# A change to a kernel

A Trainium2 kernel in Tile. Each change is traced through the code before it is run; then its result is given, and at the end why.

## The inputs

From the reference program:

~~~python
D_MODEL = 1024
BATCH = 1
SEQ = 512
DEPTH = 1
N_META = 16
EPS = 1e-6
NEG_INF = -1e30
MLA_HEADS = 16
Q_RANK = 256
KV_RANK = 128
NOPE_DIM = 64
ROPE_DIM = 32
V_DIM = 64
ROPE_THETA = 10000.0
Q_BLOCK = 128
SSM_HEADS = 16
SSM_HEAD_DIM = 64
D_INNER = SSM_HEADS * SSM_HEAD_DIM
SSM_GROUPS = 2
HEADS_PER_GROUP = SSM_HEADS // SSM_GROUPS
D_STATE = 64
CONV_WIDTH = 4
CONV_DIM = D_INNER + 2 * SSM_GROUPS * D_STATE
CHUNK = 128
N_EXPERT_GROUPS = 4
EXPERTS_PER_GROUP = 8
N_EXPERTS = N_EXPERT_GROUPS * EXPERTS_PER_GROUP
TOP_K = 2
D_EXPERT = 256
PROJ_SIZES = (Q_RANK, KV_RANK, ROPE_DIM, D_INNER, CONV_DIM, SSM_HEADS, D_MODEL, D_MODEL)
D_IN_PROJ = Q_RANK + KV_RANK + ROPE_DIM + D_INNER + CONV_DIM + SSM_HEADS + 2 * D_MODEL
kernel_name = "hybrid_mla_ssd_gated_hmoe"
~~~

The reference program's inputs, by name, type and shape:

~~~text
x: float32 [1, 512, 1024]
meta_tokens: float32 [16, 1024]
norm_mix: float32 [1, 1024]
w_in: float32 [1, 1024, 4784]
mla_q_norm: float32 [1, 256]
mla_w_uq: float32 [1, 256, 1536]
mla_kv_norm: float32 [1, 128]
mla_w_ukv: float32 [1, 128, 2048]
ssm_conv_w: float32 [1, 4, 1280]
ssm_conv_b: float32 [1, 1280]
ssm_dt_bias: float32 [1, 16]
ssm_a_log: float32 [1, 16]
ssm_d_skip: float32 [1, 16]
ssm_norm: float32 [1, 1024]
w_branch_attn: float32 [1, 1024, 1024]
w_branch_ssm: float32 [1, 1024, 1024]
w_out: float32 [1, 1024, 1024]
norm_ffn: float32 [1, 1024]
moe_w_group: float32 [1, 1024, 4]
moe_b_group: float32 [1, 4]
moe_w_expert: float32 [1, 1024, 32]
moe_b_expert: float32 [1, 32]
moe_w_gate: float32 [1, 32, 1024, 256]
moe_w_up: float32 [1, 32, 1024, 256]
moe_w_down: float32 [1, 32, 256, 1024]
norm_final: float32 [1024]
~~~

## The kernel

This version passes the check below. Parts that the changes do not touch are left out, as marked.

~~~python
from contextlib import ExitStack, contextmanager
import numpy as np
import concourse.bass as bass
import concourse.tile as tile
from concourse import mybir
from concourse._compat import with_exitstack
F32 = mybir.dt.float32
F32R = mybir.dt.float32r
BF16 = mybir.dt.bfloat16
I32 = mybir.dt.int32
U32 = mybir.dt.uint32
AF = mybir.ActivationFunctionType
ALU = mybir.AluOpType
AX = mybir.AxisListType
PSUM = bass.MemoryType.PSUM
T = 512
NM = 16
L = T + NM
D = 1024
KD = 8
H = 16
NE = 32
# ... lines 23 to 30 left out
NR_ = 8
# ... lines 32 to 42 left out
CAP = 64
GCAP = 256
# ... lines 45 to 52 left out
CST = {}
# ... lines 54 to 56 left out
    CST[_n] = (_o, _o + _w)
    _o += _w
NCST = _o
# ... lines 60 to 62 left out
def hybrid_layer(ctx: ExitStack, tc, A, out):
    nc = tc.nc
    act, dve, pool, pe = nc.scalar, nc.vector, nc.gpsimd, nc.tensor
    cp = ctx.enter_context(tc.tile_pool(name="cp", bufs=1))
    sm = ctx.enter_context(tc.tile_pool(name="sm", bufs=2))
    big = ctx.enter_context(tc.tile_pool(name="big", bufs=1))
    front = ctx.enter_context(ExitStack())
    gr = front.enter_context(tc.tile_pool(name="gr", bufs=NR_))
    gp = front.enter_context(tc.tile_pool(name="gp", bufs=NG))
# ... lines 72 to 78 left out
    psp = ctx.enter_context(tc.tile_pool(name="psp", bufs=8, space=PSUM))
    drp = ctx.enter_context(tc.tile_pool(name="drp", bufs=1, space=bass.MemoryType.DRAM))
    @contextmanager
    def in_order(*engines):
# ... lines 83 to 86 left out
        for i in traced[n:]:
            if any(i.engine == e.engine for e in engines):
                k = str(i.engine)
                if k in prev:
                    tc.add_manual_dep(i, prev[k], mybir.DependencyInfo(mybir.DependencyClass.NoSync,
                                                                       mybir.DependencyReason.DATA), reason="in_order")
                prev[k] = i.name
    def ps(name):
        return psp.tile([128, 512], F32, tag="ps", name=name)
# ... lines 96 to 100 left out
    def gt(name, dt=F32, n=L, p=gp):
        return p.tile([128, GW], dt, tag="g", name=name)[:, :n]
    def glist(name, cnt, dt=F32, n=L, p=gp):
        return [gt(f"{name}{i}", dt, n, p) for i in range(cnt)]
    pv = cp.tile([128, NPV], F32, name="pv")
    cst = cp.tile([128, NCST], F32, name="cst")
# ... lines 107 to 114 left out
    ident, tri, mask_s, ones = (cs(n) for n in ("ident", "tri", "mask_s", "ones"))
    mhalf = cp.tile([128, 4], F32, name="mhalf")
    dve.memset(mhalf, -0.5)
    one1 = cp.tile([1, 4], F32, name="one1")
    dve.memset(one1, 1.0)
    act.activation(one1[0:1, 0:1], one1[0:1, 0:1], AF.Square)
# ... lines 121 to 125 left out
    nc.scalar.dma_start(cst[:, :128], A["cst"][:, :128])
    for hh in range(2):
# ... lines 128 to 137 left out
    ic = cs("ic")
    trib, onesb = cp.tile([128, 128], BF16, name="trib"), cp.tile([128, 128], BF16, name="onesb")
    identb, maskb = cp.tile([128, 128], BF16, name="identb"), cp.tile([128, 128], BF16, name="maskb")
    def rstd_small(dst, ssum, n, p=128, w=1):
        t = sm.tile([128, 4], F32, tag="rs", name="rs", bufs=4)
        dve.tensor_scalar(t[:p, :w], ssum, 1.0 / n, EPS, op0=ALU.mult, op1=ALU.add)
        pool.tensor_tensor(dst, t[:p, :w], mhalf[:p, :w], op=ALU.pow)
    def split_into(h, l, src):
        act.activation(h, src, AF.Copy)
        dve.tensor_sub(l, src, h.bitcast(F32))
    uh, ul = btile("uh", F32R), btile("ul", F32R)
    ssq = sm.tile([128, 16], F32, tag="ssq", name="ssq", bufs=1)
    rst = sm.tile([128, 8], F32, tag="rst", name="rst", bufs=1)
    def u_rstd(i):
        p = 128 if i < 4 else NM
        junk = gq.tile([128, 2 * GW], BF16, tag="g", name="junk")[:p, :D]
        if i < 4:
            act.activation(junk, xin[:, i], AF.Square, accum_out=ssq[:, i:i + 1])
        else:
            for hh in range(2):
                act.activation(junk[:, :T], xt[i][hh][:p], AF.Square, accum_out=ssq[:p, i + hh:i + hh + 1])
            dve.tensor_add(ssq[:p, i:i + 1], ssq[:p, i:i + 1], ssq[:p, i + 1:i + 2])
        rstd_small(rst[:p, i:i + 1], ssq[:p, i:i + 1], D, p)
# ... lines 161 to 167 left out
    def u_turn(i, hh):
# ... lines 169 to 171 left out
        if (i, hh) in gained:
            act.activation(xx, xx, AF.Copy, scale=r)
# ... lines 174 to 176 left out
        for k in range(4):
            pe.transpose(pt[:, k], xx[:, k * 128:(k + 1) * 128], ident[:p, :p])
# ... lines 179 to 188 left out
    def split_w(src, name, k, eng=dve):
# ... lines 190 to 193 left out
        act.activation(r[0], src, AF.Copy)
# ... lines 195 to 224 left out
    def rms_feat(srcs, rngs, n, tag, nf=(0, 0)):
        sqs = []
        for kk, parts in enumerate(srcs):
            sq = gt("sq" + tag)
            for p_, (n0, n1) in zip(parts, rngs):
                act.activation(sq[:, n0:n1], p_, AF.Square)
# ... lines 231 to 240 left out
        pp, pb = ps("rs" + tag), [ps("rb" + tag) for _ in range((len(blocks) + 3) // 4)]
        for b, (t0, t1) in enumerate(blocks):
            for kk, sq in enumerate(sqs):
                pe.matmul(pp[:t1 - t0, b:b + 1], sq[:, t0:t1], ones[:, 0:1], start=(kk == 0), stop=(kk == len(sqs) - 1),
                          skip_group_check=True)
        m, rs = (sm.tile([128, 8], F32, tag="rf" + x, name="rf" + x, bufs=2) for x in "ms")
        full = sum(t1 - t0 == 128 for t0, t1 in blocks)
        for c0, c1, p in ((0, full, 128), (full, len(blocks), NM)):
            if c1 > c0:
                dve.tensor_scalar(m[:p, c0:c1], pp[:p, c0:c1], 1.0 / n, EPS, op0=ALU.mult, op1=ALU.add)
                pool.tensor_tensor(rs[:p, c0:c1], m[:p, c0:c1], mhalf[:p, :c1 - c0], op=ALU.pow)
        if nf[1]:
            filler(nf[1])
        r = gt("rinv" + tag)
        for b, (t0, t1) in enumerate(blocks):
            p = t1 - t0
            pe.matmul(pb[b // 4][:, (b % 4) * 128:(b % 4) * 128 + p], rs[:p, b:b + 1].to_broadcast([p, 128]),
                      ident[:p, :p], start=True, stop=True)
        for i, x in enumerate(pb):
            t0 = n0 + i * 512
            act.activation(r[:, t0:min(t0 + 512, n1)], x[:, :min(512, n1 - t0)], AF.Copy)
# ... lines 262 to 268 left out
    with in_order(act, dve, pool, pe, nc.sync):
# ... lines 270 to 296 left out
        nc.sync.dma_start(cst[:, 128:], A["cst"][:, 128:])
# ... lines 298 to 310 left out
    for d_, s_ in ((trib, cs("before")), (onesb, ones), (identb, ident), (maskb, mask_s)):
# ... lines 312 to 314 left out
    cwh = cp.tile([128, 50], F32, name="cwh")
    tc.keep_in_program_order(dve.tensor_scalar(cwh, pv[:, cw0:cw0 + 50], 0.5, None, op0=ALU.mult))
    xs = btile("xs", tag="v")
    bT = gt("bT")
    cd = glist("cd", 2, n=T)
    def conv_tile(j):
        pj = first[1] if j == 8 else proj_full(3 + j if j < 8 else j - 7, f"xbc{j}")
        xp = gt("xp", n=3 + L)
        acc = gt("cacc")
        pool.memset(xp[:, :3], 0.0)
        for p_, (n0, n1) in zip(pj, HALF):
            act.activation(xp[:, 3 + n0:3 + n1], p_, AF.Copy)
        act.activation(acc, xp[:, 3:], AF.Identity, scale=cwh[:, j * 4 + 3:j * 4 + 4], bias=cwh[:, 40 + j:41 + j])
# ... lines 328 to 342 left out
    dtr, krp = gt("dtr"), gt("krp")
    rope_k = gt("rope_k")
# ... lines 345 to 348 left out
    kro = gt("kro")
# ... lines 350 to 353 left out
    id16 = cst[64:80, CST["ident"][0] + 64:CST["ident"][0] + 80]
# ... lines 355 to 365 left out
    act.activation(aa, aa, AF.Exp, scale=-1.0)
# ... lines 367 to 380 left out
    dve.scalar_tensor_tensor(av, dtT, -1.0, nA[:, None, :].to_broadcast([128, 5, H]), op0=ALU.mult, op1=ALU.mult)
# ... lines 382 to 384 left out
    pe.matmul(pac[:, :64], tri, av[:, :4].rearrange("p c h -> p (c h)"), start=True, stop=True)
    pe.matmul(pac[:, 64:128], ones, av[:, :4].rearrange("p c h -> p (c h)"), start=True, stop=True)
    pe.matmul(pac[:NM, 128:144], tri[:NM, :NM], av[:NM, 4], start=True, stop=True)
# ... lines 388 to 398 left out
    pe.transpose(pat[:64, :128], acs[:, :4].rearrange("p c h -> p (c h)"), ident)
# ... lines 400 to 406 left out
    def latent_kv(_):
        p_ckv = proj_full(11, "ckv")
        r = rms_feat([p_ckv], HALF, 128, "kv", (1, 1))
        ckvn = gt("ckvn")
# ... lines 411 to 413 left out
    def latent_q(k):
        lat[k] = proj_x(12 + k, f"cq{k}")
        if k:
            r = rms_feat([[lat[0]], [lat[1]]], [(0, T)], 256, "q", (1, 1))
            for k in range(2):
                cqn = gt("cqn", n=T)
                dve.scalar_tensor_tensor(cqn, lat[k], pvs("g_q", k), r[:, :T], op0=ALU.mult, op1=ALU.mult)
                split_into(cqh[k], cql[k], cqn)
    ckh, ckl = gt("ckh", F32R), gt("ckl", F32R)
# ... lines 423 to 427 left out
    def gate_z(j):
        pz = proj_x(14 + j, f"z{j}")
        tz = gt("tz", n=T, p=gr)
        act.activation(tz, pz, AF.Tanh, scale=0.5)
        dve.scalar_tensor_tensor(tz, tz, 1.0, pz, op0=ALU.add, op1=ALU.mult)
        sz.append(tz)
    def gate_attn(j):
        pg = proj_x(30 + j, f"ga{j}")
        act.activation(ga[j], pg, AF.Tanh, scale=0.5)
    sg = []
    def gate_ssm(j):
        pg = proj_x(22 + j, f"gs{j}")
        sg.append(gt("sg", n=T))
        return act.activation(sg[j], pg, AF.Tanh, scale=0.5)
# ... lines 442 to 447 left out
    def ssd_a(c):
# ... lines 449 to 464 left out
        for hh in range(2):
            px = ps("px")
            for j in range(4):
                pe.transpose(px[:n, j * 128:(j + 1) * 128], xs[:, hh * 4 + j, t0:t0 + n], ident)
            hs = slice(hh * 8, hh * 8 + 8)
            xv = xdt[hh][:n].rearrange("s j (e p) -> s (j e) p", e=2)
            dve.tensor_mul(xv, px[:n].rearrange("s (e p) -> s e p", p=64),
                           dtT[:n, c, hs][:, :, None].to_broadcast([n, 8, 64]))
            if c != 3:
                pool.tensor_tensor(xdd[hh][:n].rearrange("s j (e p) -> s (j e) p", e=2), xv,
                                   dec[:n, c, hs][:, :, None].to_broadcast([n, 8, 64]), op=ALU.mult)
        if c != 3:
            pb = ps("pb")
            pe.transpose(pb[:n, :128], bT[:, t0:t0 + n], ident)
            act.activation(bdup[:n], pb[:n, :128].rearrange("s (g n) -> s g n", g=2)[:, :, None, :]
                           .to_broadcast([n, 2, 2, 64]), AF.Copy)
        if c != 4:
            eal = sx.tile([128, 2, 4], F32, tag="eal", name="eal", bufs=2)
            for g in range(2):
                act.activation(ce[g], ce[g], AF.Exp)
                dve.tensor_copy(eal[:, g], ce[g][:, :, 127])
                pool.tensor_tensor(ce[g], ce[g], cd[g][:, c * 128:(c + 1) * 128][:, None, :].to_broadcast([128, 4, 128]),
                                   op=ALU.mult)
            cbm = sx.tile([128, 2, 128], F32, tag="cbm", name="cbm", bufs=2)
            for g in range(2):
# ... lines 490 to 492 left out
                dve.tensor_mul(cbm[:, g], pcb[:, :128], tri)
            for i in range(4):
# ... lines 495 to 498 left out
                dve.tensor_mul(lm[i], lm[i], cbm[:, i // 2][:, None, :].to_broadcast([128, 4, 128]))
        st_[c] = n, t0, xdt, xdd, bdup, lm, ce, eal
    def ssd_b(c):
        n, t0, xdt, xdd, bdup, lm, ce, eal = st_.pop(c)
        prev, nxt = bd[c % 2], bd[0 if c == 4 else (c + 1) % 2]
        if c not in (3, 4):
            for g in range(2):
                for e in range(2):
                    r0 = slice(e * 64, (e + 1) * 64)
                    pool.tensor_tensor(nxt[g][r0, :, r0], prev[g][r0, :, r0],
                                       eal[r0, g][:, :, None].to_broadcast([64, 4, 64]), op=ALU.mult)
# ... lines 510 to 522 left out
        if c != 4:
            for g in range(2):
                py = ps("py")
                for j4 in range(4):
                    o = py[:, j4 * 128:(j4 + 1) * 128]
                    pe.matmul(o, prev[g][:, j4], ce[g][:, j4], start=True, stop=False, skip_group_check=True)
                    for e in range(2):
                        pe.matmul(o[e * 64:(e + 1) * 64], xdt[g][:, j4, e * 64:(e + 1) * 64],
                                  lm[2 * g + j4 // 2][:, 2 * (j4 % 2) + e], start=False, stop=True, skip_group_check=True)
# ... lines 532 to 537 left out
    def filler(n):
        for _ in range(min(n, len(fill))):
# ... lines 540 to 552 left out
    yh, yl = btile("yh", F32R, T, tag="v"), glist("yl", 8, F32R, T, gr)
# ... lines 554 to 596 left out
    wk_ = [(gt("wkh", F32R, T), gt("wkl", F32R, T)) for _ in range(2)]
    with in_order(act, dve):
        kvh, kvl = split_w(wkv[:, D:], "wv", 2)
        for i in range(2):
            split_into(*wk_[i], wkv[:, i * 512:(i + 1) * 512])
        for b in range(5):
            n = 128 if b < 4 else NM
            t0 = b * 128
            for hh in range(2):
                pvv = ps("pvv")
                mm3(pvv[:n], [((ckh[:, t0:t0 + n], ckl[:, t0:t0 + n]), (kvh[:, hh], kvl[:, hh]))])
                act.activation(vt[:, b, hh * 512:(hh + 1) * 512] if b < 4 else vm[hh][:NM], pvv[:n], AF.Copy)
    oh = btile("oh", F32R, T, tag="v")
    oh = [oh[:, j] for j in range(8)]
    ol = glist("ol", 8, F32R, T, gr)
    amask, rq_c, rq_s = gt("amask", p=gq), gt("rq_c", n=T, p=gq), gt("rq_s", n=T, p=gq)
# ... lines 613 to 618 left out
    ones_row = ones[96:97, 0:1].to_broadcast([1, L])
    for kh_, kl_ in ksets:
        split_into(kh_[64:96], kl_[64:96], kro[64:96])
        act.activation(kh_[96:97], ones_row, AF.Copy)
# ... lines 623 to 636 left out
    def q_weights(c, i):
        r = glist("wqs", 2, F32R, T, gr if c and i else gp)
# ... lines 639 to 644 left out
    def rope(n):
# ... lines 646 to 648 left out
        if i == 0:
            pr = ps("pr")
            q_mm(pr, rotw[g4 // 2], (g4 % 2) * 128)
            ra, rb = used[:2] if g4 > 1 else [gt("ra", n=T, p=p) for p in ((gr, gr) if g4 else (gq, gl_))]
            act.activation(ra, pr, AF.Copy)
# ... lines 654 to 662 left out
    def rope_split(g4):
        if g4 in rot:
            parts = [gt("rs", F32R, T, p) for p in ((gr, gr) if g4 else (gl_, gp))]
            split_into(*parts, rot[g4])
            rot[g4] = parts
    def prep(j):
# ... lines 669 to 675 left out
        for e in range(2):
# ... lines 677 to 680 left out
            for p_, (n0, n1) in zip(pk, ((0, 264), (264, 528))):
                act.activation(kh_[0:64, n0:n1], p_[r0, :264], AF.Copy)
                dve.tensor_sub(kl_[0:64, n0:n1], p_[r0, :264], kh_[0:64, n0:n1].bitcast(F32))
            act.activation(qh_[0:64], pq[r0], AF.Copy, scale=qscale)
# ... lines 685 to 690 left out
    def find_max(h):
        kh_, qh_ = ksets[h % 4][0], qsets[h % 4][0]
        mx = mxs[h] = sm.tile([128, 8], F32, tag="mx", name="mx", bufs=3)
        for parts in ([(0, 0, 144), (1, 0, 272), (3, 0, 16)], [(2, 0, 400)], [(3, 16, 528)]):
            sp, c0 = ps("sp"), 0
            for i, n0, n1 in parts:
                pe.matmul(sp[:, c0:c0 + n1 - n0], qh_[0:96, i * 128:(i + 1) * 128], kh_[0:96, n0:n1], start=True, stop=True,
                          skip_group_check=True)
                c0 += n1 - n0
            c0 = 0
            for i, n0, n1 in parts:
# ... lines 702 to 704 left out
                dve.tensor_tensor_reduce(s_, s_, amask[:, L - nk + n0:L - nk + n1], 1.0, -3.0e38,
                                         op0=ALU.add, op1=ALU.max, accum_out=mx[:, n_:n_ + 1])
                c0 += n1 - n0
        dve.tensor_tensor(mx[:, 3:4], mx[:, 3:4], mx[:, 4:5], op=ALU.max)
    def put_max(h):
        qh_, mx = qsets[h % 4][0], mxs.pop(h)
        pmr = ps("pmr")
        pe.transpose(pmr[:4, :128], mx[:, :4], ident)
        mn = sx.tile([4, 128], F32R, tag="mn", name="mn", bufs=2)
        act.activation(mn, pmr[:4, :128], AF.Copy, scale=-1.0)
        last_mn[0] = nc.scalar.dma_start(qh_[96:97].bitcast(F32).rearrange("o (i n) -> o i n", i=4), mn.bitcast(F32))
    def probs(h, h1=None):
# ... lines 717 to 720 left out
        for parts in ([0], [1], [2, 3, 4]):
            if h1 is not None and parts[0] == HP:
                put_max(h1)
            st, pb = ps("st"), (pw[:, :512], pw[:, 512:], None)[parts[0]] if parts[0] < 2 else gt("pb", n=T)
# ... lines 725 to 744 left out
    def p_times_v(j, PP, eng=pool, mid=None):
        po = ps("po")
        for b in range(5):
            if b == MB and mid:
                mid()
            for e, P in enumerate(PP):
                h = 2 * j + e
                lv = vt[:, b, h * 64:(h + 1) * 64] if b < 4 else vm[h // 8][:NM, (h % 8) * 64:(h % 8 + 1) * 64]
                pe.matmul(po[e * 64:(e + 1) * 64, QB[b][0]:], lv, P[b], start=(b == 0), stop=True, skip_group_check=True)
# ... lines 754 to 764 left out
    def spread_sums(j, pl):
        ls, l8 = spare[0] if j < 5 else gt("ls", n=T), sm.tile([128, 8], F32, tag="l8", name="l8", bufs=2)
        act.activation(ls, pl, AF.Copy)
# ... lines 768 to 771 left out
    def invert(j, l8):
# ... lines 773 to 775 left out
        li = spare[1 + j % 2] if j < 5 else gt("li", n=T)
# ... lines 777 to 783 left out
    def invert_here(pl, *mid):
        li = gt("li", n=T)
# ... lines 786 to 884 left out
    def load_gu(e, parts=(0, 1)):
        if e >= NE:
# ... lines 887 to 898 left out
    def load_dn(e, parts=None):
        if e >= NE:
# ... lines 901 to 904 left out
        for c in parts or [slice(0, D)]:
# ... lines 906 to 909 left out
    with tc.issue_after(last_li[0].ins):
# ... lines 911 to 919 left out
    def m_part(x, half, k):
        if (x, half, k // 2) not in mhl:
            mhl[x, half, k // 2] = (gt(f"m{x}", F32R, T, (gl_, gp)[half])
                                    .rearrange("p (b k n) -> p b k n", b=2, k=2))
        return mhl[x, half, k // 2][:, :, k % 2]
    for j in range(8):
        pb_ = first_ba[j] if j < 2 else branch_tile("wba", j, oh, ol)
        mt = gt("mt", n=T)
# ... lines 928 to 932 left out
        if j == 6:
            with tc.issue_after(last_load[0].ins):
# ... lines 935 to 957 left out
    w1 = []
    for kh in range(2):
        t = load_w(A["wout"][2 + kh], f"wo1{kh}").rearrange("p (k c) -> p k c", k=4)
        for k in range(4):
            w1.append((gt("w1h", F32R, T), gt("w1l", F32R, T)))
            split_into(*w1[-1], t[:, k])
    wx_.close()
    mws["a"] = ctx.enter_context(tc.tile_pool(name="mwa", bufs=1, reuse_waits="tile", side="right"))
    load_dn(1)
    load_gu(3)
    load_dn(2)
# ... lines 969 to 981 stand in the diff
    vT = {}
    def out_half(b, *mid):
        po = ps("pout")
        for k in range(KD):
            out_mm(po, b, k, *w1[k])
# ... lines 987 to 993 stand in the diff
        pt = ps("pvT")
        two = b == 3 and hh
        for i in range(2):
            c = slice(i * 256, (i + 1) * 256)
            if po is not None and (two or i == 0):
                o = c if two else slice(0, 512)
# ... lines 1000 to 1007 stand in the diff
            dve.tensor_copy(t, pt)
        else:
            act.activation(t, pt, AF.Copy)
    def logits(b, hh):
        t = vT.pop((b, hh))
        if b < 2:
            if 0 not in plgs:
                plgs[0] = plgs[1] = ps("plg")
            d_ = plgs[b][:, (b * 2 + hh) * 40:(b * 2 + hh + 1) * 40]
        else:
            if hh == 0:
                plgs[b] = ps("plg")
            d_ = plgs[b][:, :40]
        for k in range(4):
            pe.matmul(d_, t[:, k * 128:(k + 1) * 128], wr[:, hh * 4 + k], start=(k == 0 and (hh == 0 or b < 2)),
                      stop=(k == 3 and (hh == 1 or b < 2)), skip_group_check=True)
    def norm_v(b):
        rs = vq[:, 8 + b:9 + b]
# ... lines 1026 to 1033 stand in the diff
        units = []
        def rtile(shape, dt=F32):
            n = nb * int(np.prod(shape)) // (2 if dt == BF16 else 1)
            for u in units:
                if u[1] + n <= GW:
                    break
            else:
                u = [gt("ru", n=GW, p=gr), 0]
                units.append(u)
            a = u[0][:, u[1]:u[1] + n]
            u[1] += n
            if dt != F32:
                a = a.bitcast(dt)
            if len(shape) == 2:
                return a.rearrange("p (b k e) -> p b k e", b=nb, k=shape[0])
# ... lines 1049 to 1055 stand in the diff
        el = lg[:, :, 8:40]
        for i in range(nb):
            b = b0 + i
            rs, c = vq[:, 8 + b:9 + b], b * 80 if b < 2 else 0
            dve.scalar_tensor_tensor(lg[:, i], plgs[b][:, c:c + 40], rs, rbias, op0=ALU.mult, op1=ALU.add)
            if b < 2:
                dve.scalar_tensor_tensor(lg[:, i], plgs[b][:, c + 40:c + 80], rs, lg[:, i], op0=ALU.mult, op1=ALU.add)
        yield
        for b in range(nb):
            dve.max(gm[:, b], lg[:, b, 0:8])
        yield
        for b in range(nb):
            dve.max_index(gi[:, b], gm[:, b], lg[:, b, 0:8])
# ... lines 1069 to 1071 left out
        dve.tensor_tensor(pen, bc(ic[:, None, 0:4], 4), bc(gf, 4), op=ALU.not_equal)
        pool.tensor_scalar(ohc[:, b0:b1, 32:], pen, -1.0, 1.0, op0=ALU.mult, op1=ALU.add)
        yield
        for b in range(nb):
            dve.scalar_tensor_tensor(elm[:, b].rearrange("p (g e) -> p g e", g=4), pen[:, b, :, None].to_broadcast([128, 4, 8]), NEG,
                                     el[:, b].rearrange("p (g e) -> p g e", g=4), op0=ALU.mult, op1=ALU.add)
        yield
        for b in range(nb):
            dve.max(mx8[:, b], elm[:, b])
        yield
        for b in range(nb):
            dve.max_index(ix[:, b], mx8[:, b], elm[:, b])
        yield
        dve.tensor_copy(idf, ix[:, :, 0:2])
        yield
        dve.tensor_tensor(ak, bc(io32[:, None, None, :], 2, 32), bc(idf[:, :, :, None], 2, 32), op=ALU.is_equal)
        yield
# ... lines 1089 to 1095 stand in the diff
        b1, mx8, lg, gm, (gd, eg) = chosen[b0][0], *chosen[b0][9:12], chosen[b0][12][:2]
        pool.tensor_tensor(gd[:, :, 0:4], lg[:, :, 0:4], gm[:, :, 0:1].to_broadcast([128, b1 - b0, 4]), op=ALU.subtract)
# ... lines 1098 to 1104 stand in the diff
        dve.reciprocal(wk[:, :, 0:1], pg)
        dve.tensor_mul(wk[:, :, 1], wk[:, :, 0], eg[:, :, 4])
        eng = pool if b1 < 4 else dve
        eng.tensor_tensor(vw[:, :, :, 0], ak, wk[:, :, :, None].to_broadcast([128, nb, 2, 32]), op=ALU.mult)
    def rank(b0):
        b1, ak, _, vw = chosen[b0][:4]
        for b in range(b0, b1):
            for b2 in range(b + 1):
                pe.matmul(rk[:, b * 36:(b + 1) * 36], trib if b2 == b else onesb, oh12s[b2],
                          start=(b2 == 0), stop=(b2 == b), skip_group_check=True)
        act.activation(rkg[:, b0:b1], ranks(b0, b1)[:, :, 32:], AF.Copy)
        act.activation(rkf[:, b0:b1], ranks(b0, b1)[:, :, 32:], AF.Identity, bias=first1)
        for k, r in enumerate((rkf, rkg)):
            pool.tensor_tensor(vw[:, :, k, 1].rearrange("p b (g e) -> p b g e", g=4),
                               ak[:, :, k].rearrange("p b (g e) -> p b g e", g=4),
                               r[:, b0:b1, :, None].to_broadcast([128, b1 - b0, 4, 8]), op=ALU.mult)
    def ranks(b0, b1):
        return rk[:, b0 * 36:b1 * 36].rearrange("p (b e) -> p b e", e=36)
    def find_slots(b0):
        b1, ak, vt_, vw, wk, rt_, rkk, rr = chosen[b0][:8]
        nb = b1 - b0
        dve.tensor_mul(rt_, ak, ranks(b0, b1)[:, :, None, :32].to_broadcast([128, nb, 2, 32]))
        dve.tensor_reduce(rkk, rt_, axis=AX.X, op=ALU.add)
        if b1 < 4:
            for b in range(nb):
                for k in range(2):
                    pool.tensor_scalar(rr[:, b, k], io64, rkk[:, b, k:k + 1], None, op0=ALU.is_equal)
            return
        dve.tensor_tensor(rr, io64[:, None, None, :].to_broadcast([128, nb, 2, 64]),
                          rkk[:, :, :, None].to_broadcast([128, nb, 2, 64]), op=ALU.is_equal)
    def place(b0, dst, v):
        b1, rr = chosen[b0][0], chosen[b0][7]
        for b in range(b0, b1):
            for k in range(2):
                for par in range(2):
                    x = chosen[b0][v][:, b - b0, k]
                    o = dst[par * 64:(par + 1) * 64, :16 if v == 2 else 32]
                    if v != 2:
# ... lines 1143 to 1164 stand in the diff
    with in_order(pe):
        turn(0, 0)
        turn(1, 0)
        po0 = out_half(0, lambda: logits(0, 0), lambda: logits(1, 0), lambda: turn(2, 0))
        po1 = out_half(1, lambda: (logits(2, 0), turn(0, 1, po0)), lambda: turn(3, 0), lambda: (logits(0, 1), norm_v(0)))
        glx.close()
        mws["d"] = ctx.enter_context(tc.tile_pool(name="mwd", bufs=1, reuse_waits="tile", side="right"))
        load_gu(5)
        for i in range(3, ND):
            if DN_AT[i] == "d":
                load_dn(i)
        po2 = out_half(2, lambda: (logits(3, 0), turn(1, 1, po1)), lambda: None, lambda: (logits(1, 1), norm_v(1)))
        c0, c2, c3 = choose(0, 2), choose(2, 3), choose(3, 4)
        steps(c0, 4)
        po3 = out_half(3, lambda: turn(2, 1, po2), lambda: (norm_v(2), steps(c0)), lambda: (logits(2, 1), rank(0)))
        in_turn = ctx.enter_context(ExitStack())
# ... lines 1181 to 1225 stand in the diff
    mws["b"] = ctx.enter_context(tc.tile_pool(name="mwb", bufs=2, reuse_waits="tile", side="right"))
# ... lines 1227 to 1236 stand in the diff
    def gather(p):
        return nc.gpsimd.indirect_dma_start(out=xgs[p % NX], out_offset=None, in_=vd,
                                            in_offset=bass.IndirectOffsetOnAxis(ap=idx[:, p:p + 1], axis=0),
                                            bounds_check=T - 1, oob_is_err=False)
# ... lines 1241 to 1251 stand in the diff
    iot = rx.tile([128, 360], F32, tag="rx", name="iot")[:, :GCAP]
    nc.sync.dma_start(iot, bcast_row(A["iota"], GCAP))
    stores = []
    def put_rows(places, rows):
        i = nc.gpsimd.indirect_dma_start(out=out, out_offset=bass.IndirectOffsetOnAxis(ap=places, axis=0),
                                         in_=rows, in_offset=None, bounds_check=T - 1, oob_is_err=False).ins
        for j in stores:
            tc.declare_no_dep(i, j, reason="rows of other tokens")
        stores.append(i)
# ... lines 1261 to 1266 stand in the diff
            nc.sync.dma_start(fv, vd[b * 128:(b + 1) * 128, :D])
            acc = ev.tile([128, D], F32, tag="yh", name="acc", bufs=1)
            dve.tensor_copy(acc, fv)
            dve.tensor_scalar(fv, fv, vq[:, 8 + b:9 + b], 2.0, op0=ALU.mult, op1=ALU.mult)
            fT = ev.tile([128, KD, 128], F32, tag="xT", name="fT", bufs=1)
            for hh in range(2):
                pt = ps("pfT")
                for k in range(4):
                    pe.transpose(pt[:, k * 128:(k + 1) * 128], fv[:, (hh * 4 + k) * 128:(hh * 4 + k + 1) * 128], ident)
                kk = slice(hh * 4, hh * 4 + 4)
                dve.tensor_mul(fT[:, kk], pt.rearrange("p (k n) -> p k n", k=4),
                               g_ffn[:, kk, None].to_broadcast([128, 4, 128]))
            with tc.For_i(0, NE, 1) as e:
                wb = fb.tile([128, 4], F32, tag="wb", name="wb")
                nc.sync.dma_start(wb, wrd[bass.ds(e, 1)].rearrange("o p b -> p (o b)"))
                fh = ev.tile([128, 256], F32, tag="th", name="fh", bufs=1).rearrange("p (f n) -> p f n", f=2)
                for f in range(2):
                    pp = []
                    for c in (f * 128, 256 + f * 128):
                        fw = fb.tile([128, KD, 128], F32, tag="fw", name="fw", bufs=3)
# ... lines 1287 to 1292 left out
                    act.activation(fh[:, f], pp[0], AF.Tanh, scale=0.5)
                    dve.scalar_tensor_tensor(fh[:, f], fh[:, f], 1.0, pp[0], op0=ALU.add, op1=ALU.mult)
                    dve.scalar_tensor_tensor(fh[:, f], fh[:, f], 0.5, pp[1], op0=ALU.mult, op1=ALU.mult)
                for hh in range(2):
                    c = slice(hh * 512, (hh + 1) * 512)
                    fd = fb.tile([128, 2, 512], F32, tag="fw", name="fd", bufs=3)
# ... lines 1299 to 1304 left out
            yo, go = ev.tile([128, D], F32, tag="yl", name="yo", bufs=1), fb.tile([128, D], F32, tag="fw", name="go", bufs=3)
            nc.sync.dma_start(go, bcast_row(A["g_fin"], D))
            fs, fi = fb.tile([128, 2], F32, tag="fs", name="fs"), fb.tile([128, 1], I32, tag="fi", name="fi")
            act.activation(yo, acc, AF.Square, scale=D ** -0.5, accum_out=fs[:, 0:1])
# ... lines 1309 to 1311 left out
            dve.tensor_mul(fs[:, 0:1], bad[:, b:b + 1], tok1[:, b:b + 1])
# ... lines 1313 to 1319 left out
    def turn_x(p, hh):
        if p > 15:
            return
        if hh == 0:
            xT[p] = ev.tile([128, KD, 128], F32, tag="xT", name="xT", bufs=1)
        t = xT[p]
        pt = ps("pxT")
        for k in range(4):
            pe.transpose(pt[:, k * 128:(k + 1) * 128], xgs[p % NX][:, (hh * 4 + k) * 128:(hh * 4 + k + 1) * 128], ident)
        kk = slice(hh * 4, hh * 4 + 4)
        dve.tensor_mul(t[:, kk], pt.rearrange("p (k n) -> p k n", k=4),
                       g_ffn[:, kk, None].to_broadcast([128, 4, 128]))
# ... lines 1332 to 1337 stand in the diff
        nf = 1 if p < 15 else 2
        gu = [ps("gu") for _ in range(nf)]
        th, hp = (ev.tile([128, 256], F32, tag=x, name=x, bufs=n) for x, n in (("th", 1), ("hp", 2)))
        h_[p] = hp
        n = 256 // nf
        for kh in range(2):
            for f in range(nf):
                for k in range(kh * 4, kh * 4 + 4):
                    for e in range(2):
                        r, w = slice(e * 64, (e + 1) * 64), gus[place_of(2 * p + e)][:, k]
                        if nf > 1:
                            w = w.rearrange("p (g f n) -> p g f n", g=2, f=nf)[:, :, f]
                        pe.matmul(gu[f][r, :2 * n], xT[p][:, k, r], w, start=(k == 0), stop=(k == KD - 1), skip_group_check=True)
                if kh:
                    c = slice(f * n, (f + 1) * n)
                    act.activation(th[:, c], gu[f][:, :n], AF.Tanh, scale=rsl[:, p:p + 1])
# ... lines 1354 to 1356 left out
    def expert_h(p, fs=(0, 1)):
# ... lines 1358 to 1360 left out
        for f in fs:
            pe.transpose(pt[:, f * 128:(f + 1) * 128], h_[p][:, f * 128:(f + 1) * 128], ident)
        c = slice(fs[0] * 128, (fs[-1] + 1) * 128)
        act.activation(hT_[p].rearrange("p f n -> p (f n)")[:, c], pt[:, c], AF.Copy)
    def y_start(p):
        if p < 15:
            st = rx.tile([128, 360], F32R, tag="rx", name="st")[:, :GCAP]
            r = [ev.tile([128, D], F32R, tag="y" + x, name="y" + x, bufs=1) for x in "hl"]
        else:
            st = btile("st", F32R).rearrange("p k n -> p (k n)")[:, :GCAP]
            r = [mo.tile([128, D + 1], F32R, tag=f"xg{i}", name=f"yx{i}", bufs=1)[:, :D] for i in (1, 2)]
        dve.tensor_scalar(st, iot, lpos[:, p:p + 1], None, op0=ALU.is_equal)
        y_[p] = st, *r
    def y_rest(p):
        x = xgs[p % NX][:, :D]
        act.activation(x, x, AF.Copy, scale=fst[:, p:p + 1])
    yp = {}
    def y_mm(p, f, hh):
        if f == 0:
            yp[hh] = ps("y")
        for e in range(2):
            pe.matmul(yp[hh][e * 64:(e + 1) * 64], hT_[p][:, f, e * 64:(e + 1) * 64],
                      dns[(2 * p + e) % ND][:, f, hh * 512:(hh + 1) * 512],
                      start=(f == 0), stop=(f == 1), skip_group_check=True)
    def y_split(p, hh):
        _, yh_, yl_ = y_[p]
        n = 512 if p < 15 else 256
        cc = [slice(c, c + n) for c in range(hh * 512, (hh + 1) * 512, n)]
        for c in cc:
            y = xgs[p % NX][:, c]
            dve.scalar_tensor_tensor(y, yp[hh][:, c.start - hh * 512:c.stop - hh * 512], wsl[:, p:p + 1], y, op0=ALU.mult, op1=ALU.add)
            act.activation(yh_[:, c], y, AF.Copy)
        for c in cc:
            dve.tensor_sub(yl_[:, c], xgs[p % NX][:, c], yh_[:, c].bitcast(F32))
        if hh and p + NX < 16:
            gather(p + NX)
    sums = {}
    def combine(p, hh, blocks=range(2)):
        st, yh_, yl_ = y_[p]
        c = cols(hh)
        for b in blocks:
            if p % 4 == 0:
                sums[b, hh] = ps("pc")
            for n, x in enumerate((yh_, yl_)):
                pe.matmul(sums[b, hh], st[:, b * 128:(b + 1) * 128], x[:, c], start=(n == 0 and p % 4 == 0),
                          stop=(n == 1 and p % 4 == 3), skip_group_check=True)
    def cols(hh):
        return slice(hh * 512, (hh + 1) * 512)
    gdst = cp.tile([128, 2, 4], I32, name="gdst")
# ... lines 1410 to 1423 stand in the diff
    def group_places():
        for h in range(2):
            for b in range(4):
                pe.matmul(pg[:, h], rrg[:, b, h * 128:(h + 1) * 128], gtab[:, b], start=(b == 0), stop=(b == 3),
                          skip_group_check=True)
    def group_lists():
        dve.tensor_scalar(gw[:, :, 0], pg[:, :, 0], 0.5, NONE + 1.0, op0=ALU.is_lt, op1=ALU.mult)
        dve.tensor_copy(gw[:, :, 1], pg[:, :, 1])
        dve.scalar_tensor_tensor(gw[:, :, 1], pg[:, :, 0], -1.0, gw[:, :, 1], op0=ALU.add, op1=ALU.add)
        dve.tensor_add(gdst, gw[:, :, 0], gw[:, :, 1])
    fq = sm.tile([128, 16], F32, tag="fq", name="fq", bufs=1)
    fin = []
    def row(b, hh):
        return fin[0][:, b * D + hh * 512:b * D + (hh + 1) * 512]
    def load_gain():
        fin.append(btile("fin", n=T, tag="v").rearrange("p k n -> p (k n)"))
        nc.sync.dma_start(fin[0][:, 2 * D:3 * D], bcast_row(A["g_fin"], D))
    def gfin(hh):
        return fin[0][:, 2 * D + hh * 512:2 * D + (hh + 1) * 512]
    def squares(b, hh, to=None):
        act.activation(row(b, hh) if to is None else to, sums[b, hh], AF.Square, scale=D ** -0.5,
                       accum_out=fq[:, 2 * b + hh:2 * b + hh + 1])
    def norm(b):
# ... lines 1447 to 1449 left out
    def scale(b, hh):
# ... lines 1451 to 1453 left out
    def scale_gained(b, hh):
        act.activation(row(b, hh), row(b, hh), AF.Copy, scale=fq[:, 8 + b:9 + b])
    def store(g, b):
        put_rows(gdst[:, b, g:g + 1], fin[0][:, b * D:(b + 1) * D])
    LC = [slice(0, 512), slice(512, 1024)]
    with in_order(act, dve, pe, pool, nc.sync):
        for hh in range(2):
            turn_x(0, hh)
        group_tables()
        for p in range(16):
# ... lines 1464 to 1469 left out
            if p < 15:
# ... lines 1471 to 1482 left out
                for hh in range(2):
# ... lines 1484 to 1486 left out
                    if end:
                        for b in range(2):
                            squares(b, hh)
# ... lines 1490 to 1513 left out
            if end:
                for b in range(2):
                    norm(b)
                for b in range(2):
                    for hh in range(2):
                        scale(b, hh)
                    store(p // 4 - 1, b)
        junk = ev.tile([128, KD, 128], F32, tag="xT", name="junk", bufs=1).rearrange("p k n -> p (k n)")
        for b in range(2):
            combine(15, 0, (b,))
            squares(b, 0, junk[:, :512])
# ... lines 1525 to 1527 left out
        squares(0, 1, junk[:, :512])
        squares(1, 1, junk[:, 512:])
        norm(0)
        norm(1)
        for b in range(2):
            scale_gained(b, 0)
            scale(b, 1)
            store(3, b)
PAIRED = np.arange(32).reshape(2, 16).T.ravel()
# ... lines 1537 to 1542 left out
def constants():
    c = np.zeros((128, NCST), np.float32)
    def put(name, a, p=128):
        c[:p, CST[name][0]:CST[name][0] + a.shape[1]] = a
    i = np.arange(128)
    put("ident", np.eye(128, dtype=np.float32))
    put("tri", (i[:, None] <= i[None, :]).astype(np.float32))
    put("mask_s", np.where(i[None, :] >= i[:, None], 0.0, NEG).astype(np.float32))
    put("before", (i[:, None] < i[None, :]).astype(np.float32))
    put("ic", np.concatenate([np.tile(np.arange(4, dtype=np.float32), (128, 1)),
                              np.tile(np.arange(32, dtype=np.float32), (128, 1)),
                              np.tile(np.where(np.arange(64) < CAP, np.arange(64), -1).astype(np.float32), (128, 1)),
# ... lines 1555 to 1559 left out
def rope_tables():
# ... lines 1561 to 1563 left out
    rk = np.concatenate([np.concatenate(p)[PAIRED] for p in ((co, co), (-si, si))])
    scale = np.float32(96 ** -0.5)
    rq = np.stack([np.tile(rk[i * 32:(i + 1) * 32, NM:], (4, 1)) for i in range(2)]) * scale
    return rk, rq
# ... lines 1568 to 1572 left out
def lay_out(inp):
    g = {k: np.asarray(v) for k, v in inp.items()}
    f = np.float32
    r = {"x": g["x"][0], "meta": g["meta_tokens"], "cst": constants()}
# ... lines 1577 to 1608 left out
    r["moe_gu"] = gu.reshape(NE, 8, 128, 512).transpose(0, 2, 1, 3).reshape(NE, 128, 4096)
    r["moe_dn"] = g["moe_w_down"][0].reshape(NE, 2, 128, 1024).transpose(0, 2, 1, 3).reshape(NE, 128, 2048)
    wr = np.concatenate([g["moe_w_group"][0], np.zeros((D, 4), f), g["moe_w_expert"][0]], -1)
# ... lines 1612 to 1616 left out
def kernel(**inputs):
# ... lines 1618 to 1625 left out
    out = nc.dram_tensor("out_0_dram", (T, D), F32, kind="ExternalOutput").ap()
# ... lines 1627 to 1629 left out
    return r.results[0]["out_0_dram"].reshape(1, T, D)
~~~

## The check

Each version is built for the chip and then run in the instruction-level simulator with its race detector on. The run must end, and the outputs must be finite and agree with the reference within bounds. A version can fail by a data race, a semaphore race, a deadlock, NaN or inf, wrong values, a read of memory that it has not written, or a refusal by the build. The simulator fills memory that was never written with NaN and refuses most reads of bytes that still belong to an earlier tile. Tile gives a tile its slot at its first write; tiles of one tag take their slots in the order in which the code first writes them, while other ready work may be reordered; a deadlock over slots is found when the kernel is built.

## Change 1, to the kernel above

~~~diff
--- before.py
+++ after.py
@@ -969,13 +969,13 @@
     vd = drp.tile([T, D + 1], F32, name="vd")
     vq = sm.tile([128, 16], F32, tag="vq", name="vq", bufs=1)
     plgs, rk, tb, tw = {}, ps("rk"), ps("tb"), ps("tw")
-    wrest = cp.tile([128, NE, 4], F32, name="wrest")
     io32, io64, tok1 = ic[:, 4:36], ic[:, 36:100], ic[:, 100:104]
     ohc = cp.tile([128, 4, 36], BF16, name="ohc")
     first1 = cp.tile([128, 1], F32, name="first1")
     pool.memset(first1, FIRST)
     rkg, rkf = (cp.tile([128, 4, 4], F32, name=x) for x in ("rkg", "rkf"))
-    gk, bad, fine = (cp.tile([128, 4], F32, name=x) for x in ("gk", "bad", "fine"))
+    rkc = cp.tile([128, 4, 2], F32, name="rkc")
+    vws = cst[:, CST["tri"][0]:CST["before"][1]].rearrange("p (b k v e) -> p b k v e", b=4, k=2, v=2)
     g_ffn = pv[:, PV["g_ffn"][0]:PV["g_ffn"][1]]
     tc.keep_in_program_order(dve.scalar_tensor_tensor(wr, wr, 2.0, g_ffn[:, :, None].to_broadcast([128, KD, 40]),
                                                       op0=ALU.mult, op1=ALU.mult))
@@ -987,7 +987,7 @@
             if k % 2 and k // 2 < len(mid):
                 mid[k // 2]()
         return po
-    last_rs, last_sq = [None], [None]
+    last_rs, last_vd = [None], [None]
     def turn(b, hh, po=None):
         h = h2[:, b, hh * 512:(hh + 1) * 512]
         t = vT[b, hh] = gt("vbT", n=T, p=gr)
@@ -1000,8 +1000,8 @@
                 dve.scalar_tensor_tensor(h[:, o], po[:, o], 0.5, h[:, o], op0=ALU.mult, op1=ALU.add)
             for k in (2 * i, 2 * i + 1):
                 pe.transpose(pt[:, k * 128:(k + 1) * 128], h[:, k * 128:(k + 1) * 128], ident)
-        last_sq[0] = act.activation(gt("sqv", n=T, p=gr), h, AF.Square, scale=2 * D ** -0.5, accum_out=vq[:, 2 * b + hh:2 * b + hh + 1])
-        nc.sync.dma_start(vd[b * 128:(b + 1) * 128, hh * 512:(hh + 1) * 512], h)
+        act.activation(gt("sqv", n=T, p=gr), h, AF.Square, scale=2 * D ** -0.5, accum_out=vq[:, 2 * b + hh:2 * b + hh + 1])
+        last_vd[0] = nc.sync.dma_start(vd[b * 128:(b + 1) * 128, hh * 512:(hh + 1) * 512], h)
         if two:
             return lambda: [dve.tensor_copy(t[:, i * 256:(i + 1) * 256], pt[:, i * 256:(i + 1) * 256]) for i in range(2)]
         elif hh:
@@ -1026,8 +1026,7 @@
         t = sm.tile([128, 1], F32, tag="sq1", name="ms4", bufs=4)
         dve.tensor_scalar(t, vq[:, 2 * b:2 * b + 1], vq[:, 2 * b + 1:2 * b + 2], 4 * EPS, op0=ALU.add, op1=ALU.add)
         pool.tensor_tensor(rs, t, mhalf[:, :1], op=ALU.pow)
-        q = nc.scalar if b < 3 else nc.sync
-        last_rs[0] = q.dma_start(vd[b * 128:(b + 1) * 128, D:D + 1], rs)
+        last_rs[0] = nc.scalar.dma_start(vd[b * 128:(b + 1) * 128, D:D + 1], rs)
     oh12s, chosen = [], {}
     def choose(b0, b1):
         nb = b1 - b0
@@ -1049,7 +1048,7 @@
             return a.rearrange("p (b e) -> p b e", b=nb) if shape else a
         def bc(a, *n):
             return a.to_broadcast([128, nb, *n])
-        vt_, vw, rr = rtile([2, 32]), rtile([4, 32]).rearrange("p b (k v) e -> p b k v e", k=2), rtile([2, 64])
+        vt_, vw, rr = rtile([2, 32]), vws[:, b0:b1], rtile([2, 64])
         ak, rt_, lg, elm, oh12 = rtile([2, 32]), rtile([2, 32]), rtile([40]), rtile([32]), ohc[:, b0:b1, :32]
         gm, gi, gf, pen = rtile([8]), rtile([8], U32), rtile([1]), rtile([4])
         mx8, ix, idf = rtile([8]), rtile([8], U32), rtile([2])
@@ -1089,7 +1088,7 @@
         dve.tensor_add(oh12, ak[:, :, 0], ak[:, :, 1])
         for b in range(nb):
             oh12s.append(ohc[:, b0 + b])
-        chosen[b0] = b1, ak, vt_, vw, rtile([2]), rt_, rtile([2]), rr, rtile([2]), mx8, lg, gm, [rtile(n) for n in ([5], [5], [], [1], [1], [4])]
+        chosen[b0] = b1, ak, vt_, vw, rtile([2]), rt_, rkc[:, b0:b1], rr, None, mx8, lg, gm, [rtile(n) for n in ([5], [5], [], [1])]
         yield
         pool.tensor_tensor(vt_, ak, bc(tok1[:, b0:b1, None, None], 2, 32), op=ALU.mult)
     def weigh_exp(b0):
@@ -1098,7 +1097,7 @@
         pool.tensor_tensor(gd[:, :, 4], mx8[:, :, 1], mx8[:, :, 0], op=ALU.subtract)
         act.activation(eg, gd, AF.Exp)
     def weigh(b0):
-        b1, ak, vt_, vw, wk, rt_, rkk, rr, wx, mx8, lg, gm, (gd, eg, sg_, pg, e2, _) = chosen[b0]
+        b1, ak, vt_, vw, wk, rt_, rkk, rr, wx, mx8, lg, gm, (gd, eg, sg_, pg) = chosen[b0]
         nb = b1 - b0
         dve.tensor_reduce(sg_, eg[:, :, 0:4], axis=AX.X, op=ALU.add)
         dve.scalar_tensor_tensor(pg[:, :, 0], eg[:, :, 4], 1.0, sg_, op0=ALU.add, op1=ALU.mult)
@@ -1143,22 +1142,13 @@
                         o = o.rearrange("p (v e) -> p v e", v=2)
                     pe.matmul(o, rr[:, b - b0, k], x[..., par::2],
                               start=(b == 0 and k == 0), stop=(b == 3 and k == 1), skip_group_check=True)
-    def overflow(b0):
-        b1, ak, vt_, vw, wk, rt_, rkk, rr, wx = chosen[b0][:9]
-        g4_ = chosen[b0][12][5]
-        pool.tensor_tensor(g4_, ohc[:, b0:b1, 32:], rkg[:, b0:b1], op=ALU.mult)
-        pool.tensor_tensor(g4_[:, :, :2], g4_[:, :, :2], g4_[:, :, 2:], op=ALU.add)
-        pool.tensor_tensor(gk[:, b0:b1], g4_[:, :, 0], g4_[:, :, 1], op=ALU.add)
-        bd_ = bad[:, b0:b1]
-        pool.tensor_scalar(wx, rkk, CAP - 0.5, None, op0=ALU.is_gt)
-        pool.tensor_scalar(bd_, gk[:, b0:b1], GCAP - 0.5, None, op0=ALU.is_gt)
-        pool.tensor_tensor(bd_, bd_, wx[:, :, 0], op=ALU.add)
-        pool.tensor_tensor(bd_, bd_, wx[:, :, 1], op=ALU.add)
-        pool.tensor_scalar(fine[:, b0:b1], bd_, 0.5, None, op0=ALU.is_lt)
-        pool.tensor_scalar(bd_, bd_, 0.5, None, op0=ALU.is_gt)
-        pool.tensor_tensor(wx, wk, bd_[:, :, None].to_broadcast([128, b1 - b0, 2]), op=ALU.mult)
-        pool.tensor_tensor(rt_, ak, wx[:, :, :, None].to_broadcast([128, b1 - b0, 2, 32]), op=ALU.mult)
-        pool.tensor_tensor(wrest.rearrange("p e b -> p b e")[:, b0:b1], rt_[:, :, 0], rt_[:, :, 1], op=ALU.add)
+    def left_out(gk, bad):
+        g4_, w2 = sm.tile([128, 4, 4], F32, tag="g4_", name="g4_", bufs=1), sm.tile([128, 4, 2], F32, tag="w2", name="w2", bufs=1)
+        dve.tensor_mul(g4_, ohc[:, :, 32:], rkg)
+        dve.tensor_reduce(gk, g4_, axis=AX.X, op=ALU.add)
+        dve.tensor_scalar(w2, rkc, CAP - 0.5, None, op0=ALU.is_gt)
+        dve.tensor_tensor(w2[:, :, 0], w2[:, :, 0], w2[:, :, 1], op=ALU.max)
+        dve.scalar_tensor_tensor(bad, gk, GCAP - 0.5, w2[:, :, 0], op0=ALU.is_gt, op1=ALU.max)
     def steps(g, n=99):
         for _, _ in zip(range(n), g):
             pass
@@ -1181,45 +1171,41 @@
         in_turn.enter_context(in_order(act, dve, pool))
         steps(c2, 5)
         find_slots(0)
-        weigh_exp(0)
         copies = turn(3, 1, po3)
-        steps(c2)
-        rank(2)
+        steps(c2, 3)
         copies()
         norm_v(3)
+        weigh_exp(0)
+        steps(c2)
+        logits(3, 1)
+        rank(2)
         weigh(0)
-        logits(3, 1)
         place(0, tb, 2)
+        weigh_exp(2)
         steps(c3, 10)
-        weigh_exp(2)
         steps(c3)
         find_slots(2)
         rank(3)
+        place(2, tb, 2)
+        cnt = ps("cnt")
         for b in range(4):
-            pe.matmul(rk[:, 144:176], onesb, oh12s[b][:, :32], start=(b == 0), stop=(b == 3), skip_group_check=True)
-        place(2, tb, 2)
+            pe.matmul(cnt[:, :32], onesb, oh12s[b][:, :32], start=(b == 0), stop=(b == 3))
+        place(0, tw, 3)
         find_slots(3)
         weigh_exp(3)
         place(3, tb, 2)
+        ovf, ovi = sm.tile([128, 1], F32, tag="sq1", name="ovf", bufs=4), cp.tile([128, 1], I32, name="ovi")
+        dve.tensor_reduce(ovf, cnt[:, :32], axis=AX.X, op=ALU.max)
+        dve.tensor_scalar(ovi, ovf, CAP + 0.5, None, op0=ALU.is_gt)
         weigh(2)
-        ovf, ovi = sm.tile([128, 1], F32, tag="sq1", name="ovf", bufs=4), cp.tile([128, 1], I32, name="ovi")
-        dve.tensor_reduce(ovf, rk[:, 144:176], axis=AX.X, op=ALU.max)
-        dve.tensor_scalar(ovi, ovf, CAP + 0.5, None, op0=ALU.is_gt)
         lpos = cp.tile([128, 16], F32, name="lpos")
         wsl, rsl = cp.tile([128, 16], F32, name="wsl"), cp.tile([128, 16], F32, name="rsl")
         idx = cp.tile([128, 16], I32, name="idx")
         dve.tensor_scalar(idx, tb[:, :16], float(NONE), None, op0=ALU.add)
         weigh(3)
-        for b in (0, 2, 3):
-            place(b, tw, 3)
-        dve.tensor_scalar(wsl, tw[:, :16], 2.0, None, op0=ALU.mult)
-        dve.tensor_copy(lpos, tw[:, 16:32])
+        place(2, tw, 3)
+        place(3, tw, 3)
         in_turn.close()
-    n_traced = len(nc.cur_bb.bb.instructions)
-    overflow(0)
-    overflow(2)
-    overflow(3)
-    overs = nc.cur_bb.bb.instructions[n_traced:]
     front.close()
     ev = ctx.enter_context(tc.tile_pool(name="ev", bufs=2, reuse_waits="tile"))
     mws["c"] = ctx.enter_context(tc.tile_pool(name="mwc", bufs=3, reuse_waits="tile", side="right"))
@@ -1227,10 +1213,10 @@
     mo = ctx.enter_context(tc.tile_pool(name="mo", bufs=2, reuse_waits="tile", side="right"))
     xgs = [mo.tile([128, D + 1], F32, tag=f"xg{i}", name=f"xg{i}", bufs=1) for i in range(NX)]
     for x in xgs:
-        tc.add_manual_dep(act.activation(x, ident[:, 0:1].to_broadcast([128, D + 1]), AF.Copy, scale=0.0).ins, last_sq[0].ins.name,
-                          mybir.DependencyInfo(mybir.DependencyClass.NoSync, mybir.DependencyReason.DATA), reason="behind the squares")
+        tc.add_manual_dep(act.activation(x, ident[:, 0:1].to_broadcast([128, D + 1]), AF.Copy, scale=0.0).ins, last_rs[0].ins.name,
+                          mybir.DependencyInfo(mybir.DependencyClass.NoSync, mybir.DependencyReason.DATA), reason="behind the norm")
     load_gu(6)
-    with tc.issue_after(last_rs[0].ins):
+    with tc.issue_after(last_vd[0].ins):
         for i in range(3, ND):
             if DN_AT[i] == "c":
                 load_dn(i)
@@ -1241,11 +1227,8 @@
     flag = cp.tile([128, 1], F32, name="flag")
     with in_order(pool):
         for p in range(NX):
-            first3 = gather(p)
+            gather(p)
         pool.memset(flag, 0.0)
-    for i in overs:
-        tc.add_manual_dep(i, first3.ins.name, mybir.DependencyInfo(mybir.DependencyClass.NoSync, mybir.DependencyReason.DATA),
-                          reason="behind the gathers")
     fence = drp.tile([128, 1], F32, name="fence")
     with tc.issue_after(nc.sync.dma_start(fence, flag).ins):
         load_gu(EV)
@@ -1261,6 +1244,13 @@
     over = nc.values_load(ovi[0:1, 0:1], min_val=0, max_val=1)
     with tc.If(over > 0), tc.tile_pool(name="fb", bufs=1, side="right") as fb:
         wrd = drp.tile([NE, 128, 4], F32, name="wrd")
+        gk_, bad = fb.tile([128, 4], F32, tag="gk_", name="gk_"), fb.tile([128, 4], F32, tag="bad", name="bad")
+        left_out(gk_, bad)
+        wrest, wv = (fb.tile([128, n], F32, tag=x, name=x) for x, n in (("wrest", NE * 4), ("wv", NE)))
+        wrest = wrest.rearrange("p (e b) -> p e b", b=4)
+        for b in range(4):
+            dve.tensor_add(wv, vws[:, b, 0, 0], vws[:, b, 1, 0])
+            dve.tensor_scalar(wrest[:, :, b], wv, bad[:, b:b + 1], None, op0=ALU.mult)
         nc.sync.dma_start(wrd.rearrange("e p b -> p e b"), wrest)
         for b in range(4):
             fv = fb.tile([128, D], F32, tag="fw", name="fv", bufs=3)
@@ -1332,6 +1322,8 @@
         if hh == 0:
             return
         rh = xgs[p % NX][:, D:D + 1]
+        if p == 0:
+            dve.tensor_scalar(wsl, tw[:, :16], 2.0, None, op0=ALU.mult)
         dve.tensor_copy(rsl[:, p:p + 1], rh)
         dve.scalar_tensor_tensor(wsl[:, p:p + 1], wsl[:, p:p + 1], rh, rh, op0=ALU.mult, op1=ALU.mult)
     def expert_gu(p):
@@ -1410,14 +1402,17 @@
     gtab = cp.tile([128, 4, 2, 4], BF16, name="gtab")
     rrg = ev.tile([128, D], F32R, tag="yh", name="rrg", bufs=1)[:, :T].bitcast(BF16).rearrange("p (b n) -> p b n", b=4)
     gw = cp.tile([128, 2, 2, 4], F32, name="gw")
-    fst = cp.tile([128, 16], F32, name="fst")
+    fst, gk, bad = (cp.tile([128, n], F32, name=x) for x, n in (("fst", 16), ("gk", 4), ("bad", 4)))
     def group_tables():
         goh = ohc[:, :, 32:]
+        left_out(gk, bad)
+        dve.tensor_scalar(bad, bad, -1.0, 1.0, op0=ALU.mult, op1=ALU.add)
+        dve.tensor_copy(lpos, tw[:, 16:32])
         dve.tensor_scalar(fst, lpos, FIRST, None, op0=ALU.is_ge)
         dve.scalar_tensor_tensor(lpos, fst, -FIRST, lpos, op0=ALU.mult, op1=ALU.add)
         for b in range(4):
             dve.tensor_scalar(rrg[:, b], iot, gk[:, b:b + 1], None, op0=ALU.is_equal)
-        dve.scalar_tensor_tensor(gtab[:, :, 0], goh, ic[:, 104:105], fine[:, :, None].to_broadcast([128, 4, 4]),
+        dve.scalar_tensor_tensor(gtab[:, :, 0], goh, ic[:, 104:105], bad[:, :, None].to_broadcast([128, 4, 4]),
                                  op0=ALU.mult, op1=ALU.mult)
         dve.tensor_mul(gtab[:, :, 1], goh, ic[:, 105:109, None].to_broadcast([128, 4, 4]))
     pg = ps("pg")[:, :16].rearrange("p (b v g) -> p b v g", b=2, v=2)
~~~

### Trace

1. Hunks in order.
   - The cp tiles `wrest`, `gk`, `bad` and `fine` go. `rkc` [128,4,2] comes, and `vws` becomes a view of `cst` from `tri` to the end of `before`.
   - `last_sq` becomes `last_vd`, set on the sync DMA in `turn`.
   - `norm_v(3)` stores its `rs` through `nc.scalar`.
   - `choose` takes `vw` from `vws` and `rkk` from `rkc`. The `chosen` tuple gets `None` in place 8 and four scratch tiles. `weigh` unpacks four.
   - `overflow` becomes `left_out`.
   - The tail is reordered, and the counts move from `rk[:, 144:176]` to a new PSUM tile `cnt`.
   - The `xgs` fills follow `last_rs`; the loads follow `last_vd`.
   - The `overs` edges go.
   - The If block builds `wrest` from `vws`.
   - `wsl` and `lpos` are read from `tw` in `turn_x` and `group_tables`.

2. Does the view have the right size? "p (b k v e)" with b=4, k=2, v=2 and `e` unnamed needs 16*e columns, and `nb,2,2,32` in `weigh` needs e=32, so 512 columns. The matrices `tri`, `mask_s`, `ones` and `before` are each used or copied as 128x128, which gives 4*128 = 512. The table that fixes their order is left out. `cst[:, :128]` is loaded first and `ident` is needed early, which agrees with `ident` lying ahead of the view. Nothing printed contradicts 512.

3. Is anything in those columns read after `vw` is written? The first write is the pool product in `rank(0)`, inside `out_half(3)`. Printed uses of `tri`, `ones`, `mask_s` and `before` are the bf16 copies, `pac`, `cbm`, `rms_feat` and `ones_row`, all earlier in program order. Later matmuls use `trib` and `onesb`, separate tiles, and `ident`, outside the view. The earlier readers are WAR dependencies that Tile tracks, so the overwrite is ordered. `ic` is read later, but as a separately named region it is not one of the four.

4. Shapes of the new `vw`. For b0=0: `vws[:, 0:2]` is [128,2,2,2,32]; `vw[:, :, :, 0]` is [128,2,2,32], matching `ak`. `vw[:, :, k, 1]` is [128,2,32] and splits to g=4, e=8. In `place(3, tw, 3)`, `x` is [128,2,32], and `x[..., par::2]` is [128,2,16] into 32 columns. Both fields are written for each group: 0 by `weigh`, 1 by `rank`, before `place(b, tw, 3)`.

5. Does the tuple unpack? Thirteen entries, thirteen names in `weigh`, and a four-tuple in the last. `chosen[b0][:8]` still gives eight to `find_slots`; index 12 still gives `gd, eg` through `[:2]`. The `None` is bound to `wx` and not used in the lines printed.

6. The tail by hand.
   - `steps(c2, 5)`, `steps(c2, 3)`, `steps(c2)`: `zip(range(n), g)` asks the range first, so no step is lost.
   - `rank(2)` needs `oh12s[2]`, appended by the finished c2.
   - `logits(3, 1)` needs `copies()`, which stands earlier.
   - `weigh(0)` follows `weigh_exp(0)`.
   - `place(0, tw, 3)` follows `weigh(0)`.
   - `place(2, tw, 3)` follows `weigh(2)`, and `weigh(3)` follows `weigh_exp(3)`.
   - `start` is true only for b=0,k=0 on each 64-partition half of `tw`, so a later `place` adds. `tb` and `tw` are different tiles, and the Trainium skill's PSUM page confines a first matmul's clearing to its own bank and written quadrants.

7. Can `cnt` exhaust PSUM? At `turn(3, 1)` the live tiles are `rk`, plg2, plg3, pout and pvT: five. When `cnt` is written, pout, pvT and the plgs are finished, leaving `rk`, `tb` and `cnt`; `tw` then makes four of eight. `tw` now stays live through the If and `turn_x(0)`: seven slots remain for pfT, two `pp` and the down products. Some fallback lines are left out; the visible tiles do not fill seven. `pg` takes no slot until it is written.

8. Slots of `gr`. Removing `vw` shrinks the scratch. With nb=1 the sum is about 445 columns, one unit; with nb=2 about 870, which first fit packs into two. The in-order chains follow program order, so the shorter lifetimes add no wait backward.

9. Engine edges. The last `last_rs` is an ACT DMA, and the fills it precedes are ACT activations. The last `last_vd` is a sync DMA, the engine the b=3 store had, and `issue_after` binds that engine's loads. ACT meets `norm_v(3)`'s DMA waiting on pool's `rs`; pool's earlier work does not need a later ACT instruction. The gather's read of `vd` column D against that DMA is a tracked DRAM tile dependency, so queue order is not relied on.

10. `left_out`. It reads `ohc`, `rkg` and `rkc`, all cp tiles, so `front.close()` does not remove them. `g4_` is [128,4,4], reduced to `gk` [128,4]. `w2` is 0/1; `bad` is the max of two 0/1 values. All are DVE operands in SBUF starting at partition 0. In the If, `bad` is the fb tile, and the fallback's `bad[:, b:b + 1]` sees it. Afterwards the name is rebound to the cp tile before `group_tables` runs, where 1 - bad equals the old `fine`.

11. `wrest` in the If: `wv` sums the two weighted one-hots, times `bad`, into stride-4 columns. That equals the old product, and the DMA view is [128,32,4]. No write after `weigh` touches field 0.

12. `wsl` is first written in `turn_x(0, 1)`, just before its product, and `turn_x(0)` is called ahead of the loop. `lpos` is written in `group_tables` ahead of `fst` and of any printed `y_start`. Neither name is read before that in the printed lines.

13. Space: cp loses about 512 bytes net and sm gains 96. fb gains about 704, so only the If grows, by about 300 bytes per partition. The total cannot be formed.

14. Forecast: the riskiest access is the write of `vws` over the constants, closed by every printed reader standing earlier and the bf16 copies serving later matmuls. The remaining doubt is the hidden constant order, the fallback's space and its PSUM count. A pass is expected.

Verdict before the run: it passes the check (chance of passing: 78 in 100).

### Result

The version deadlocked.

~~~text
DeadlockException: Deadlock detected!
Tile pfT_5367 (needed by I-5336, BassTileConditionalBlock from kernel.py::1245) is waiting for a slot of tag 'ps' of pool 'psp' (bufs=8); only 1 of that tag's slots is held (by tw_4869), but this control-flow block can't start until as many are free as its body uses.
If the tiles on a line above must be live at the same time, raise bufs= for their tag or give some of them another tag.
  line 1622, in kernel: with _tile.TileContext(nc, schedule_with_timeline_sim=True) as tc:
~~~

## Trying a fix

The message names the `tc.If` as the block that waits for slots of tag `ps`, first for `pfT`; `tw` holds 1 of 8. This block starts only when as many slots are free as its body uses. With 1 held, 7 are free, so the body must ask for all 8; step 7 noticed the held slot but judged seven enough. The change moved both reads that empty `tw` past the block: `wsl` into `turn_x`, `lpos` into `group_tables`. `tw` cannot be released before those reads, and they stand behind the block that waits for its slot. This repair puts both reads ahead of the `If`; moving one leaves the slot held. Right after `place(3, tw, 3)`, the last write, they need no other tile and the new order of the tail stays.

~~~diff
--- before.py
+++ after.py
@@ -1206,4 +1206,6 @@
         place(2, tw, 3)
         place(3, tw, 3)
+        dve.tensor_scalar(wsl, tw[:, :16], 2.0, None, op0=ALU.mult)
+        dve.tensor_copy(lpos, tw[:, 16:32])
         in_turn.close()
     front.close()
@@ -1323,6 +1325,4 @@
             return
         rh = xgs[p % NX][:, D:D + 1]
-        if p == 0:
-            dve.tensor_scalar(wsl, tw[:, :16], 2.0, None, op0=ALU.mult)
         dve.tensor_copy(rsl[:, p:p + 1], rh)
         dve.scalar_tensor_tensor(wsl[:, p:p + 1], wsl[:, p:p + 1], rh, rh, op0=ALU.mult, op1=ALU.mult)
@@ -1408,5 +1408,4 @@
         left_out(gk, bad)
         dve.tensor_scalar(bad, bad, -1.0, 1.0, op0=ALU.mult, op1=ALU.add)
-        dve.tensor_copy(lpos, tw[:, 16:32])
         dve.tensor_scalar(fst, lpos, FIRST, None, op0=ALU.is_ge)
         dve.scalar_tensor_tensor(lpos, fst, -FIRST, lpos, op0=ALU.mult, op1=ALU.add)
~~~

Both reads of `tw` now precede the `If`, so its slot is released, and the message lists no other holder. `wsl` and `lpos` are `cp` tiles, written once and unused until `turn_x` and `group_tables`, so the values stay the same. No tile is added. What the deadlock may have hidden is the larger `fb` pool, the hidden order of the constants under `vws`, or a race in the reordered tail; these remain the main doubt. Chance of passing: 85 in 100.

The patched version passed the check.

The run confirms that with both reads ahead of the `If` the check passes; neither read was tried alone, and the patched version was not run on a chip. The patch cures the fault and gives up only the change's later reads of `tw`. The forecast's "written once" is false: `turn_x` multiplies `wsl` in place by column, and `group_tables` rewrites `lpos`. That the body asks for all the slots is inferred.

## Why change 1 failed

A Tile `If` is scheduled as one unit, and, as the message states for this block, it can't start until as many slots of the tag are free as its body uses. A tile is released only after all its accessors. Before the change, both reads of `tw` stood in the tail, before `in_turn.close()`, so its slot could be freed before the block.

On a chip. The build stops while the instructions are being ordered, so no program exists and nothing reaches a chip.

The trace in hindsight. Step 7 went wrong. It saw the fact, "`tw` now stays live through the If and `turn_x(0)`", then closed it with "the visible tiles do not fill seven". It counted the tiles it could see in the body, as if the block took slots one at a time like straight-line code, although further lines of the body are left out.

That `tw` now spanned the block could be seen in the print.

Step 12 checked only that `wsl` and `lpos` are written before use, and did not ask what the delay does to `tw`. Two counts were also off without bearing on the result: step 7 held `plg2` live at `turn(3, 1)`, though `steps(c2, 5)` had already read it, and step 8's 870 should be 890, twice its 445. Step 14 named the `vws` overwrite as the riskiest access; the patched version keeps it and passes.

To carry over. When a change moves the last use of a pool tile from before a Tile control-flow block, such as an `If`, to after it, and the body uses the tile's tag, treat the tile as holding its slot against the whole block, and compare the free slots with what the block's body uses of that tag, not with the tiles live at one moment.
